# A change to a kernel

A Trainium2 kernel in raw Bass. Each change is traced through the code before it is run; then its result is given, and at the end why.

## The inputs

From the reference program:

~~~python
D_MODEL = 1024
BATCH = 1
SEQ = 128
DEPTH = 2
DEC_BATCH = 1
DEC_SEQ = 512
PAST_LEN = 128
GRID_W = 64
EPS = 1e-6
Q_BLOCK = 128
DA_H = 4
DA_HD = 64
DA_W = DA_H * 2 * DA_HD
ROPE_BASE = 10000.0
SSM_H = 8
SSM_P = 64
SSM_G = 2
SSM_HG = SSM_H // SSM_G
SSM_N = 128
SSM_DI = SSM_H * SSM_P
SSM_CHUNK = 128
CONV_W = 5
CONV_CH = SSM_DI + 2 * SSM_G * SSM_N
NA_H = 8
NA_HD = 64
NA_W = NA_H * NA_HD
WIN_R = 8
WIN_C = 16
QB_C = 16
IN_SIZES = (DA_W, DA_W, DA_W, SSM_DI, CONV_CH, 2 * SSM_H, NA_W, NA_W, NA_W)
IN_W = 3 * DA_W + SSM_DI + CONV_CH + 2 * SSM_H + 3 * NA_W
N_EXPERTS = 32
TOP_K = 4
EXPERT_FF = 128
SHARED_FF = 256
ROUTE_SCALE = 2.5
kernel_name = "hybrid_diffusion_trunk_step"
~~~

The reference program's inputs, by name, type and shape:

~~~text
x_prompt: float32 [1, 128, 1024]
x_sample: float32 [1, 512, 1024]
c: float32 [1, 1024]
cache_da_k: float32 [1, 2, 4, 128, 2, 64]
cache_da_v: float32 [1, 2, 4, 128, 128]
cache_na_k: float32 [1, 2, 8, 128, 64]
cache_na_v: float32 [1, 2, 8, 128, 64]
state_ssm_f: float32 [1, 2, 8, 64, 128]
state_ssm_b: float32 [1, 2, 8, 64, 128]
c_ctx: float32 [1024]
w_ada: float32 [2, 1024, 6144]
b_ada: float32 [2, 6144]
g_pre1: float32 [2, 1024]
g_post1: float32 [2, 1024]
g_pre2: float32 [2, 1024]
g_post2: float32 [2, 1024]
w_in: float32 [2, 1024, 4624]
w_gate: float32 [2, 1024, 3072]
da_lambda: float32 [2, 4, 64]
da_subln: float32 [2, 128]
ssm_conv_w: float32 [2, 5, 1024]
ssm_conv_b: float32 [2, 1024]
ssm_dt_bias: float32 [2, 2, 8]
ssm_a_log: float32 [2, 2, 8]
ssm_d: float32 [2, 8]
ssm_norm: float32 [2, 512]
na_rpb: float32 [2, 8, 15, 31]
w_br_da: float32 [2, 512, 1024]
w_br_ssm: float32 [2, 512, 1024]
w_br_na: float32 [2, 512, 1024]
w_out: float32 [2, 1024, 1024]
w_router: float32 [2, 1024, 32]
b_router: float32 [2, 32]
w_e_gate: float32 [2, 32, 1024, 128]
w_e_up: float32 [2, 32, 1024, 128]
w_e_down: float32 [2, 32, 128, 1024]
w_s_gate: float32 [2, 1024, 256]
w_s_up: float32 [2, 1024, 256]
w_s_down: float32 [2, 256, 1024]
~~~

## The kernel

This version passes the check below. Parts that the changes do not touch are left out, as marked.

~~~python
import math
from contextlib import ExitStack
import concourse.bass as bass
import numpy as np
from concourse import mybir
F32 = mybir.dt.float32
ALU = mybir.AluOpType
ACT = mybir.ActivationFunctionType
AX = mybir.AxisListType
P = 128
D = 1024
KT = D // P
DEPTH = 2
CTX = 128
LAT = 512
TOK = CTX + LAT
TILES = TOK // P
# ... lines 18 to 35 left out
SEC = 512
# ... lines 37 to 39 left out
UNROLL = 2
# ... lines 41 to 44 left out
PER_TURN = UNROLL * GRAIN
MAX_TURNS = 2 * TOK // PER_TURN + GROUPS
TABLE = UNROLL * MAX_TURNS + 2
# ... lines 48 to 70 left out
def shape_constants():
# ... lines 72 to 79 left out
    base = np.concatenate([m.astype(np.float32) for m in
# ... lines 81 to 103 left out
    return {"k_iota": iota, "k_base": base, "k_rope": rope, "k_mask": mask.reshape(P, -1), "k_lam": lam, "k_fold": fold}
class Link:
    def __init__(self, sem):
        self.sem, self.n = sem, 0
# ... lines 108 to 125 left out
def load_section(cx, sp, L, i, first=False):
# ... lines 127 to 137 left out
    if kind == "ada":
        fm(w["w_ada"], which * SEC, (which + 1) * SEC, wide)
    elif kind == "in":
        fm(w["w_in"], OFF[which], OFF[which] + SEC, wide)
    elif kind == "gate":
        fm(w["w_gate"], which * SEC, (which + 1) * SEC, wide)
    elif kind == "br":
        src = w[{"a": "w_br_da", "s": "w_br_ssm", "n": "w_br_na"}[which]]
        sp.dma_start(slot.rearrange("p (k n) -> p k n", k=4),
                     src[bass.ds(L, 1)].rearrange("l (k p) n -> p (l k) n", p=P)).then_inc(lay.ring_full[s], 16)
    elif kind == "out":
        sp.dma_start(wide, w["w_out"][bass.ds(L, 1), :, which * SEC:(which + 1) * SEC].rearrange(
            "l (k p) n -> p (l k) n", p=P)).then_inc(lay.ring_full[s], 16)
    elif kind == "shared_up":
        fm(w["w_s_gate"], 0, SFF, wide[:, :, 0:SFF])
        fm(w["w_s_up"], 0, SFF, wide[:, :, SFF:2 * SFF])
def load_behind(cx, sp, L, a, b):
    for i in range(AT[L][a] + SLOTS, min(AT[L][b] + SLOTS + 1, len(SECTIONS[L]))):
        load_section(cx, sp, L, i)
def section_ready(cx, pe, key):
    i = AT[cx.L][key]
    pe.wait_ge(cx.ring_full[i % SLOTS], full_count(cx.L, i))
    return cx.ring[:, i % SLOTS, :]
def project_fm(cx, pe, wide, c, lat, ctx, hT=None, kt_n=KT):
    hT = cx.hT if hT is None else hT
    for k in range(kt_n):
        pe.matmul(lat, wide[:, k, c], hT[:, k, CTX:TOK], start=(k == 0), stop=(k == kt_n - 1))
    for k in range(kt_n):
        last = pe.matmul(ctx, wide[:, k, c], hT[:, k, 0:CTX], start=(k == 0), stop=(k == kt_n - 1))
    return last
def project_tm(cx, pe, wide, t, out):
# ... lines 169 to 174 stand in the diff
        self.slot, self.tmp, self.row = slot, tmp, row
        self.loaded, self.mm, self.out = cx.sem(name + "_loaded"), cx.sem(name + "_mm"), cx.sem(name + "_out")
        self.fold_mm, self.fold_out = cx.sem(name + "_fold_mm"), cx.sem(name + "_fold_out")
        self.stored = [cx.sem(f"{name}_stored{b}") for b in range(2)]
        self.row_stored = cx.sem(name + "_row_stored")
    def is_gate(self, i):
        return 0 <= i < len(self.which) and self.which[i] // 2 not in MOD_OF
    def gates_to(self, i):
        return sum(self.is_gate(j) for j in range(i))
    def stores_to(self, i):
        return 32 * sum(not self.is_gate(j) for j in range(i % 2, i, 2))
    def load(self, eng, i):
        if i < len(self.which):
            a = self.which[i] * SEC
            eng.dma_start(self.slot[:, :].rearrange("p (k n) -> p k n", k=KT),
                          self.cx.w["w_ada"][self.L, :, a:a + SEC].rearrange("(p k) n -> p k n", k=KT)).then_inc(
                self.loaded, 16)
    def products(self, pe, i):
        if not 0 <= i < len(self.which):
            return
        pe.wait_ge(self.loaded, 16 * (i + 1))
        if i >= len(self.banks):
            pe.wait_ge(self.out, i - len(self.banks) + 1)
        for k in range(KT):
            j = k % 4
            ins = pe.matmul(self.cx.ps[32 * j:32 * j + 32, self.banks[i % len(self.banks)], :], self.cx.csT[:, k, :],
                            self.slot[:, k * SEC:(k + 1) * SEC], start=(k < 4), stop=(k >= 4))
# ... lines 202 to 214 left out
    def take(self, act, i):
# ... lines 216 to 225 left out
        if not self.is_gate(i):
# ... lines 227 to 229 left out
            for g in range(2):
                act.dma_start(to[g, :, half * SEC:(half + 1) * SEC], self.tmp[g:P:32, i % 2, :]).then_inc(
                    self.stored[i % 2], 16)
    def take_fold(self, act, i):
# ... lines 234 to 242 left out
        act.dma_start(self.cx.gate_rows[self.L, section // 3, :, half * SEC:(half + 1) * SEC], self.row).then_inc(
# ... lines 244 to 310 left out
def stage_first(nc, cx):
    w = cx.w
    L = 0
    with ExitStack() as st:
        def sb(name, shape):
            return st.enter_context(nc.sbuf_tensor(name, shape, F32))
        x = sb("first_x", [P, TILES, D])
        xn = sb("first_xn", [P, TILES, D])
        craw = sb("first_c", [P, 2, KT])
        tmp = sb("first_t", [P, 4, SEC])
        ms = sb("first_ms", [P, 3, TILES])
        mods = Mods(sb("first_mods", [P, 184]))
        sem = cx.sem
        ps = cx.ps
        block = st.enter_context(nc.Block())
        @block.sync
        def _(sp):
            sp.dma_start(craw[:, 0, :], w["c_ctx"].rearrange("(p k) -> p k", k=KT)).then_inc(sem("c_in"), 16)
            sp.dma_start(craw[:, 1, :], w["c"].rearrange("o (p k) -> (o p) k", k=KT)).then_inc(sem("c_in"), 16)
            load_section(cx, sp, L, 0, first=True)
            load_x(cx, sp, L, x, sem("x_loaded"))
            for i in range(1, SLOTS):
                load_section(cx, sp, L, i, first=True)
            for i in range(2):
                sp.dma_start(mods.bias[:, i, :], w["b_ada"][L, i * D:(i + 1) * D].rearrange(
                    "(p k) -> p k", k=KT)).then_inc(sem("mods_in"), 16)
            sp.dma_start(mods.gain, w["g_pre1"][L].rearrange("(p k) -> p k", k=KT)).then_inc(sem("mods_in"), 16)
            for i in range(SLOTS, 2 * SLOTS):
# ... lines 339 to 344 stand in the diff
                for k in range(KT):
                    j = k % 4
                    ins = pe.matmul(ps[32 * j:32 * j + 32, i, :], cx.csT[:, k, :], wide[:, k * SEC:(k + 1) * SEC],
                                    start=(k < 4), stop=(k >= 4))
                ins.then_inc(sem("ada_mm"), 1)
                pe.wait_ge(sem("ada_mm"), i + 1)
                pe.sem_inc(cx.ring_free, 1)
            for s in range(2):
                pe.wait_ge(sem("ada_out"), 2 * s + 2)
                for k in range(KT):
                    c = (s * KT + k) * 2
                    ins = pe.matmul(ps[:, 4, c:c + 2], tmp[:, 2 * s:2 * s + 2, :].rearrange("p b n -> p (b n)")[:, k:D:KT],
                                    cx.fold[:, 0:2], start=True, stop=True)
            ins.then_inc(sem("ada_turned"), 1)
            pe.wait_ge(sem("xn_ready"), TILES)
            pe.wait_ge(sem("mods_known"), 1)
            for k in range(KT):
                if k >= 4:
                    pe.wait_ge(sem("h_lat_ready"), k - 3)
                    pe.wait_ge(sem("h_ctx_ready"), k - 3)
                for t in range(TILES):
                    out = ps[:, 4 + k % 4, 0:P] if t == 0 else ps[:, k % 4, tok(t - 1)]
                    ins = pe.transpose(out, xn[:, t, k:D:KT], cx.ident)
# ... lines 368 to 415 left out
def stage_ssm(nc, cx, L):
    w = cx.w
    sem = cx.sem
    LE, GT, GE, LT, ONES = cx.le, cx.gt, cx.ge, cx.lt, cx.ones
    with ExitStack() as st:
# ... lines 421 to 448 left out
        ps = cx.ps
        ada = AdaJob(cx, "ada_s", 0, (4, 5, 10, 11, 6, 7, 8, 9), (7,), 5, cx.mixT[:, :, :].rearrange("p a b -> p (a b)")[
            :, 0:KT * SEC], mt[:, 2, :, :].rearrange("p (b h) s -> p b (h s)", b=2),
# ... lines 452 to 485 left out
        def _(pe):
            pe.wait_ge(sem("ssm_conv_in"), 48)
            pe.transpose(ps[:, 7, 0:52], rows[:, :], cx.ident[0:52, 0:52]).then_inc(sem("cols_turned"), 1)
# ... lines 489 to 524 left out
            def turn_xb(t):
# ... lines 526 to 528 left out
                for m in range(4):
                    pe.transpose(ps[:, t % 2, m * P:(m + 1) * P], cv[m][:, conv_tile(t)], cx.ident)
                for m in range(2):
                    ins = pe.transpose(ps[:, 2 + t % 2, m * P:(m + 1) * P], cv[4 + m][:, conv_tile(t)], cx.ident)
                ins.then_inc(sem("xs_turned"), 1)
            def turn_h0(d):
                pe.wait_ge(sem("h0_loaded"), 32)
                for m in range(4):
                    ins = pe.transpose(ps[:, d, m * P:(m + 1) * P], am[:, 4 * d + m, :], cx.ident)
# ... lines 538 to 546 left out
            def turn_final(n):
                pe.wait_ge(sem("ds_used"), n + 1)
                for m in range(4):
                    ins = pe.transpose(ps[:, 2 + n, m * P:(m + 1) * P], tmp[:, m * P:(m + 1) * P], cx.ident)
# ... lines 551 to 623 left out
            def segments(n):
                pe.wait_ge(sem("am_ready"), n + 1)
                if n:
                    pe.wait_ge(sem("seg_exp"), n)
# ... lines 628 to 638 left out
                        ins = pe.matmul(ps[:, 3, h * 64:(h + 1) * 64], mt[:, (2 * t + d) % 3, h, :],
                                        xdt[:, t % 2, d, h * 64:(h + 1) * 64], start=(d == 0), stop=(d == 1))
                ins.then_inc(sem("y_mm"), 1)
            for t in range(TILES):
                if t:
                    pe.wait_ge(sem("cb_out"), t)
                for g in range(SSM_G):
                    ins = pe.matmul(ps[:, 0, g * P:(g + 1) * P], cv[4 + g][:, conv_tile(t)], cv[6 + g][:, conv_tile(t)],
                                    start=True, stop=True)
                ins.then_inc(sem("cb_mm"), 1)
                segments(2 * t)
                if t:
                    gate_lat(2 + t)
                    within(t - 1)
                segments(2 * t + 1)
                if t:
                    gate_ctx(2 + t)
                    pe.wait_ge(sem("y_done"), t)
                    for d in range(2):
                        for g in range(SSM_G):
                            ins = pe.matmul(ps[:, 4 + d, g * 256:(g + 1) * 256], cv[6 + g][:, conv_tile(t)],
                                            state[d][:, t - 1, g * 256:(g + 1) * 256], start=True, stop=True)
                    ins.then_inc(sem("yoff_mm"), 1)
# ... lines 662 to 667 stand in the diff
                    pe.wait_ge(sem("ossm_lat"), m - 1)
                    pe.wait_ge(sem("ossm_ctx"), m - 1)
                for t in range(TILES):
                    out = ps[:, 2 + m % 2, 0:P] if t == 0 else ps[:, m % 2, tok(t - 1)]
                    ins = pe.transpose(out, xs[:, t, m * P:(m + 1) * P], cx.ident)
                ins.then_inc(sem("ossm_turned"), 1)
        @block.scalar
        def _(act):
            def lat_out(m):
                act.wait_ge(sem("xb_mm"), m + 1)
                if m >= 4:
                    act.wait_ge(sem("conv_done"), m - 3)
                act.activation(xp[:, m % 4, 4 + CTX:4 + TOK], ps[:, m % 2, :], ACT.Copy).then_inc(
                    sem("xb_lat_out"), 1)
            def conv_silu(m):
                act.wait_ge(sem("conv_done"), m + 1)
                act.activation(cv[m][:, 2:XPW - 2], cv[m][:, 2:XPW - 2], ACT.Silu).then_inc(sem("xb_silu"), 1)
            def z_out(t):
                act.wait_ge(sem("z_mm"), t + 1)
                act.activation(sz[:, t, :], ps[:, 4 + t % 2, :], ACT.Silu).then_inc(sem("z_out"), 1)
            def xs_out(t):
                act.wait_ge(sem("xs_turned"), t + 1)
                act.activation(xs[:, t, :], ps[:, t % 2, :], ACT.Copy).then_inc(sem("xs_out"), 1)
# ... lines 691 to 774 left out
            for t in range(TILES):
                for d in range(2):
# ... lines 777 to 780 left out
                    act.activation(mt[:, n % 3, :, :].rearrange("p h s -> p (h s)"),
                                   ps[:, 1:3, :].rearrange("p b s -> p (b s)"), ACT.Exp).then_inc(sem("seg_exp"), 1)
# ... lines 783 to 834 left out
        def _(dve):
# ... lines 836 to 912 left out
            for t in range(TILES):
# ... lines 914 to 921 left out
                for d in range(2):
                    n = 2 * t + d
                    dve.wait_ge(sem("seg_exp"), n + 1)
# ... lines 925 to 942 left out
                    y = xs[:, t, g * 256:(g + 1) * 256]
                    ins = dve.tensor_scalar(y, y, st2[:, 2, 2 * t + g:2 * t + g + 1], None, ALU.mult)
            ins.then_inc(sem("y_normed"), 1)
            for m in range(4):
                dve.wait_ge(sem("ossm_turned"), m + 1)
                dve.tensor_scalar(cx.oT[:, m, 0:CTX], ps[:, 2 + m % 2, 0:P], nrm[:, m:m + 1], None, ALU.mult).then_inc(
                    sem("ossm_ctx"), 1)
def stage_mix_s(nc, cx, L):
    sem = cx.sem
    ps = cx.ps
    with ExitStack() as st:
        block = st.enter_context(nc.Block())
        @block.sync
        def _(sp):
            load_behind(cx, sp, L, ("br", "s"), ("br", "s"))
        @block.tensor
        def _(pe):
            wide = section_ready(cx, pe, ("br", "s")).rearrange("p (k n) -> p k n", k=4)
            for m in range(KT):
                b = 2 * (m % 4)
                if m >= 4:
                    pe.wait_ge(sem("mix_s_out"), m - 3)
                project_fm(cx, pe, wide, slice(m * P, (m + 1) * P), ps[:, b, :], ps[:, b + 1, 0:P], cx.oT, 4).then_inc(
# ... lines 966 to 971 stand in the diff
                b = 2 * (m % 4)
                to = cx.mixT[:, m, :]
                dve.wait_ge(sem("mix_s_mm"), m + 1)
                dve.scalar_tensor_tensor(out=to[:, CTX:TOK], in0=to[:, CTX:TOK], scalar=1.0, in1=ps[:, b, :],
                                         op0=ALU.add, op1=ALU.mult)
                dve.scalar_tensor_tensor(out=to[:, 0:CTX], in0=to[:, 0:CTX], scalar=1.0, in1=ps[:, b + 1, 0:P],
                                         op0=ALU.add, op1=ALU.mult).then_inc(sem("mix_s_out"), 1)
HALF = TOK // 2
KH = KT // 2
def stage_mix(nc, cx, L, n, branch, g0):
    sem = cx.sem
    ps = cx.ps
    BR = 4
    PRODUCTS = ("p1", "p2", "p6", "p7", "p5", "p4", "p3")
    PAIRS = KT // 2
    first, second = slice(0, HALF), slice(HALF, TOK)
    with ExitStack() as st:
        def sb(name, shape):
            return st.enter_context(nc.sbuf_tensor(f"{name}{n}_{L}", shape, F32))
        gate = sb("mix_gate", [P, 2, 2, TOK])
        prod = sb("mix_prod", [P, 2, TOK])
        T = sb("mix_T", [P, 4, KH, HALF])
        S = sb("mix_S", [P, 2, 4, KH, P])
# ... lines 995 to 999 left out
        def name(s):
            return sem(f"mix{n}_{s}")
        def bank(q, i):
# ... lines 1003 to 1012 left out
        def _(pool):
            for q in range(PAIRS):
# ... lines 1015 to 1025 left out
        def _(pe):
            def product(q, i, left, right, free=None):
                if free:
                    pe.wait_ge(name(free[0]), free[1])
                for k in range(KH):
                    ins = pe.matmul(ps[:, bank(q, i), 0:HALF], left[:, k, :], right[:, k, :], start=(k == 0),
                                    stop=(k == KH - 1))
                ins.then_inc(name(PRODUCTS[i]), 1)
            def gates(q):
# ... lines 1035 to 1046 left out
                product(q, 3, s3, T[:, 2], before and ("c12", q))
                product(q, 4, s1, T[:, 0], ("u2", q + 1))
                if q == 0:
                    pe.wait_ge(name("turned"), 4)
                product(q, 5, a22, T[:, 3], ("c11", q + 1))
                pe.wait_ge(name("sums"), 4 * q + 4)
                product(q, 6, s4, h22, ("u2", q + 1))
                if q == 1:
                    pe.wait_ge(name("p3"), q + 1)
                    pe.sem_inc(cx.ring_free, 1)
            def branches(q):
                wb = section_ready(cx, pe, ("br", branch)).rearrange("p (k n) -> p k n", k=4)
                if q:
                    pe.wait_ge(name("gated"), 2 * q)
                for c in range(2):
                    for x, half in enumerate((first, second)):
                        for k in range(4):
                            ins = pe.matmul(ps[:, BR + 2 * c + x, 0:HALF], wb[:, k, (2 * q + c) * P:(2 * q + c + 1) * P],
                                            cx.oT[:, k, half], start=(k == 0), stop=(k == 3))
                ins.then_inc(name("branch_mm"), 1)
            branches(0)
            gates(0)
            for q in range(1, PAIRS):
                gates(q)
                branches(q)
            pe.wait_ge(name("p3"), PAIRS)
# ... lines 1073 to 1078 stand in the diff
                b = q % 2
                act.wait_ge(name("c11"), q + 1)
                act.activation(gate[:, b, 0, first], gate[:, b, 0, first], ACT.Tanh, scale=0.5)
                act.wait_ge(name("c22"), q + 1)
                act.activation(gate[:, b, 1, second], gate[:, b, 1, second], ACT.Tanh, scale=0.5)
                act.wait_ge(name("c21"), q + 1)
                act.activation(gate[:, b, 1, first], gate[:, b, 1, first], ACT.Tanh, scale=0.5)
                act.wait_ge(name("c12"), q + 1)
                act.activation(gate[:, b, 0, second], gate[:, b, 0, second], ACT.Tanh, scale=0.5).then_inc(
                    name("sig"), 1)
        @block.vector
        def _(dve):
            step = cx.vlink
            dve.tensor_tensor(T[:, 0], h12, h11, ALU.subtract).then_inc(name("turned"), 1)
            dve.wait_ge(name("turned"), 1)
            dve.tensor_tensor(T[:, 1], h22, T[:, 0], ALU.subtract).then_inc(name("turned"), 1)
            dve.tensor_tensor(T[:, 2], h22, h12, ALU.subtract).then_inc(name("turned"), 1)
            dve.wait_ge(name("turned"), 2)
            dve.tensor_tensor(T[:, 3], h21, T[:, 1], ALU.subtract).then_inc(name("turned"), 1)
            def gates(q):
                b = q % 2
                out = [ps[:, bank(q, i), 0:HALF] for i in range(7)]
                dve.wait_ge(name("p2"), q + 1)
                dve.tensor_copy(u4, out[0]).then_inc(name("p1_out"), 1)
# ... lines 1103 to 1117 left out
                dve.tensor_tensor(gate[:, b, 0, second], out[6], u4, ALU.add).then_inc(name("c12"), 1)
# ... lines 1119 to 1130 left out
            for q in range(1, PAIRS):
                merge(q - 1)
                gates(q)
            merge(PAIRS - 1)
def stage_da(nc, cx, L):
    w = cx.w
    sem = cx.sem
    ps = cx.ps
    KW = TOK + PAST
    units = [(t, h) for t in range(TILES) for h in range(DA_H)]
    with ExitStack() as st:
# ... lines 1142 to 1161 left out
        if L + 1 < DEPTH:
            ada = AdaJob(cx, "ada_d", L + 1, (0, 1, 2, 3, 6, 7, 4, 5), (6,), 7, sb("da_ada_w", [P, KT * SEC]),
                         cx.late[:, 0:2, 0:SEC], cx.late[0:2, 2, 0:SEC])
# ... lines 1165 to 1193 left out
        def _(pe):
# ... lines 1195 to 1235 left out
            for h in range(DA_H):
                ins = pe.transpose(ps[:, 0, h * P:(h + 1) * P], stage[:, h, :], cx.ident)
            ins.then_inc(sem("da_kc_turned"), 1)
            for h in range(DA_H):
                ins = pe.transpose(ps[:, 1, h * P:(h + 1) * P], kT[:, h, 0:CTX], cx.ident)
# ... lines 1241 to 1260 left out
                        pe.matmul(ps[:, b[m] + 1, 0:320], q[m], k[m][:, CTX + 320:CTX + 640], start=True,
                                  stop=True).then_inc(sem("da_scores"), 1)
            def turn(u):
                pe.wait_ge(sem("da_a_ready"), u + 1)
                keys = 1 if units[u][0] == 0 else 5
                for c in range(1, keys):
                    pe.transpose(ps[:, 6, (c - 1) * P:c * P], e[:, u % 2, 0, c * P:(c + 1) * P], cx.ident)
                if u:
                    pe.wait_ge(sem("da_o_out"), u)
                pe.transpose(ps[:, 7, 0:P], e[:, u % 2, 0, 0:P], cx.ident).then_inc(sem("da_turned"), 1)
            def values(u):
                t, h = units[u]
                pe.wait_ge(sem("da_aT_out"), u + 1)
                keys = 1 if t == 0 else 5
                for c in range(keys):
                    ins = pe.matmul(ps[:, 7, 256:384], aT[:, c, :], v[:, c + (t > 0), h * P:(h + 1) * P],
                                    start=(c == 0), stop=(c == keys - 1))
                ins.then_inc(sem("da_o_mm"), 1)
            pe.wait_ge(sem("da_cache_v"), 16)
            scores(0)
            for u in range(len(units)):
                if u + 1 < len(units):
                    scores(u + 1)
                if u:
# ... lines 1285 to 1290 stand in the diff
                    pe.wait_ge(sem("oda_lat"), h - 1)
                    pe.wait_ge(sem("oda_ctx"), h - 1)
                for t in range(TILES):
                    out = ps[:, 2 + h % 2, 0:P] if t == 0 else ps[:, h % 2, tok(t - 1)]
                    ins = pe.transpose(out, o[:, t, h * P:(h + 1) * P], cx.ident)
                ins.then_inc(sem("oda_turned"), 1)
        @block.scalar
        def _(act):
            ada.load(act, 0)
            for n in range(8):
                act.wait_ge(sem("da_mm"), n + 1)
                dst = qT if n < 4 else kT
                act.activation(dst[:, n % 4, -LAT:], ps[:, n % 2, :], ACT.Copy,
                               scale=DA_HD ** -0.5 if n < 4 else 1.0).then_inc(sem("da_lat_out"), 1)
                if n == 7:
                    ada.take_fold(act, 6)
                ada.take(act, n)
            ada.take_fold(act, 7)
            ada.settle(act)
            act.wait_ge(sem("da_small"), 64)
            act.wait_ge(sem("da_lam_sums"), 1)
            act.activation(ls[:, 2:4], ls[:, 0:2], ACT.Exp).then_inc(sem("da_lam_exp"), 1)
            for t in range(TILES):
                act.wait_ge(sem("da_v_mm"), t + 1)
# ... lines 1315 to 1439 left out
def stage_na(nc, cx, L):
    w = cx.w
    sem = cx.sem
    ps = cx.ps
# ... lines 1444 to 1446 left out
    with ExitStack() as st:
# ... lines 1448 to 1465 left out
        if L + 1 < DEPTH:
            ada = AdaJob(cx, "ada_n", L + 1, (8, 9, 10, 11), (4,), 5, sb("na_ada_w", [P, KT * SEC]),
                         cx.late[:, 0:2, 0:SEC], cx.late[0:2, 2, 0:SEC])
# ... lines 1469 to 1474 left out
        def _(sp):
# ... lines 1476 to 1490 left out
            for t in range(1, TILES):
                sp.wait_ge(sem("na_v_out"), t + 1)
# ... lines 1493 to 1511 left out
        def _(pe):
            wide = section_ready(cx, pe, ("in", "nv")).rearrange("p (k n) -> p k n", k=KT)
            for t in range(TILES):
                if t >= 2:
                    pe.wait_ge(sem("na_v_out"), t - 1)
                project_tm(cx, pe, wide, t, ps[:, 6 + t % 2, :]).then_inc(sem("na_v_mm"), 1)
            pe.wait_ge(sem("na_v_mm"), TILES)
            pe.sem_inc(cx.ring_free, 1)
            for n in range(8):
                q, m = n < 4, n % 4
                wide = section_ready(cx, pe, ("in", "nq" if q else "nk")).rearrange("p (k n) -> p k n", k=KT)
                if n >= 2:
                    pe.wait_ge(sem("na_lat_out"), n - 1)
                    pe.wait_ge(sem("na_ctx_out"), n - 1)
                c = slice(m * P, (m + 1) * P)
                project_fm(cx, pe, wide, c, ps[:, n % 2, :], ps[:, 2 + n % 2, 0:P]).then_inc(sem("na_mm"), 1)
                if n % 2 == 0:
                    ada.products(pe, n // 2)
                if n in (5, 7):
                    ada.fold(pe, 2 + n // 7)
                if m == 3:
                    pe.wait_ge(sem("na_mm"), n + 1)
                    pe.sem_inc(cx.ring_free, 1)
            pe.wait_ge(sem("na_cache_k"), 16)
            pe.wait_ge(sem("na_lat_out"), 8)
            pe.wait_ge(sem("na_ctx_out"), 8)
            for c in range(4):
                ins = pe.transpose(ps[:, 0, c * P:(c + 1) * P],
                                   stage[:, 2 * c:2 * c + 2, :].rearrange("p h d -> p (h d)"), cx.ident)
            ins.then_inc(sem("na_kc_turned"), 1)
# ... lines 1542 to 1550 stand in the diff
                if g >= 2:
                    if units[2 * g - 4][0] == 0:
                        pe.wait_ge(sem("na_exp"), 2 * g - 2)
                    else:
                        pe.wait_ge(sem("na_s_read"), 2 * g - 2 - NA_H)
                c = h // 2
                q = [qT[64 * x:64 * x + 64, c, tok(b)] for x in range(2)]
                k = [kT[64 * x:64 * x + 64, c, :] for x in range(2)]
                out = [ps[:, 2 * (g % 2) + x, :] for x in range(2)]
                if b == 0:
                    for x in range(2):
                        pe.matmul(out[x][:, 0:CTX], q[x], k[x][:, 0:CTX], start=True, stop=True).then_inc(
                            sem("na_scores"), 1)
                else:
                    j = b - 1
                    for x in range(2):
                        pe.matmul(out[x][:, 0:NKEY], q[x],
                                  grid(k[x][:, CTX + PAST:KW])[:, :, col0(j):col0(j) + WCOLS], start=True, stop=True)
                    for x in range(2):
                        pe.matmul(out[x][:, NKEY:ALLK], q[x], k[x][:, CTX:CTX + PAST], start=True,
                                  stop=True).then_inc(sem("na_scores"), 1)
            def turn(u):
                pe.wait_ge(sem("na_exp"), u + 1)
                if u >= 2:
                    pe.wait_ge(sem("na_pT_out"), u - 1)
                for c in range(1 if units[u][0] == 0 else 3):
                    ins = pe.transpose(ps[:, 4 + u % 2, c * P:(c + 1) * P], pr[:, u % 2, c * P:(c + 1) * P], cx.ident)
# ... lines 1578 to 1594 left out
            def output(b):
# ... lines 1596 to 1598 left out
                for c in range(4):
                    ins = pe.transpose(ps[:, 7, c * P:(c + 1) * P], o[:, b % 2, c * P:(c + 1) * P], cx.ident)
# ... lines 1601 to 1615 left out
        def _(act):
            ada.load(act, 0)
            for t in range(TILES):
                act.wait_ge(sem("na_v_mm"), t + 1)
                dst = v0[:, 0, :] if t == 0 else vlo[:, t - 1, :]
                act.activation(dst, ps[:, 6 + t % 2, :], ACT.Copy).then_inc(sem("na_v_out"), 1)
# ... lines 1622 to 1727 left out
def stage_tail(nc, cx, L, m, x):
    w = cx.w
    sem = cx.sem
    ps = cx.ps
    with ExitStack() as st:
# ... lines 1733 to 1785 left out
        def at(n, i):
            return i * UNROLL + n
        @block.sync
        def _(sp):
# ... lines 1790 to 1820 left out
            for s in range(GROUPS):
# ... lines 1822 to 1825 left out
                if s >= 2:
                    passed = turns(sp, s - 2)
                    sp.wait_ge(sem("tile_up"), passed * UNROLL)
                for c in range(LANES):
                    load_up(s, c, which[c])
                if s >= 2:
                    sp.wait_ge(sem("tile_down"), passed * UNROLL)
# ... lines 1833 to 1835 left out
        def _(pool):
# ... lines 1837 to 1866 left out
            with pool.Fori(0, count) as i:
                for n in range(2, UNROLL + 2):
                    gather(n, i)
                    scatter(n - 2, i)
            for b in range(2):
                pool.wait_ge(sem(f"y_stored{b}"), count * (16 * UNROLL // 2) + 16)
            pool.wait_ge(sem("xg_ready1"), count * (16 * UNROLL // 2) + 16)
            pool.wait_ge(sem("xg_ready0"), count * (16 * UNROLL // 2) + 16)
            pool.sem_inc(sem("pool_go"), 1)
        @block.tensor
        def _(pe):
# ... lines 1878 to 1886 left out
            def turn_norm(t):
# ... lines 1888 to 1891 left out
                for k in range(KT):
                    ins = pe.transpose(ps[:, 4 + k // 4, (k % 4) * P:(k % 4 + 1) * P], xn[:, t, k:D:KT], cx.ident)
# ... lines 1894 to 1903 left out
            def rows_low(t):
# ... lines 1905 to 1907 left out
                for k in range(4):
                    ins = pe.transpose(ps[:, 6, k * P:(k + 1) * P], cx.hT[:, k, tok(t)], cx.ident)
                ins.then_inc(sem("rows_low_turned"), 1)
            def rows_high(t):
                pe.wait_ge(sem("h_high"), t + 1)
                pe.wait_ge(sem("rows_low_out"), t + 1)
                for k in range(4):
                    ins = pe.transpose(ps[:, 6, k * P:(k + 1) * P], cx.hT[:, 4 + k, tok(t)], cx.ident)
# ... lines 1916 to 1934 left out
            rows_low(TILES - 1)
            sh = section_ready(cx, pe, ("shared_up", 0)).rearrange("p (k n) -> p k n", k=KT)
            def shared(c, up):
                a = up * SFF + c * P
                b = 4 * c
                return project_fm(cx, pe, sh, slice(a, a + P), ps[:, b + up, :], ps[:, b + 2, up * P:(up + 1) * P])
            pe.wait_ge(sem("mixed_out"), TILES)
            shared(0, 0)
            rows_high(TILES - 1)
            pe.wait_ge(sem("mask_ready"), 1)
            for t in range(TILES):
                out = ps[:, 7, t * NE:(t + 1) * NE]
                for b in range(t):
                    pe.matmul(out, cx.ones, mask[:, b, :], start=(b == 0), stop=False)
                pe.matmul(out, cx.lt, mask[:, t, :], start=(t == 0), stop=True)
            for b in range(TILES):
                ins = pe.matmul(ps[:, 7, TILES * NE:(TILES + 1) * NE], cx.ones, mask[:, b, :], start=(b == 0),
                                stop=(b == TILES - 1))
            ins.then_inc(sem("rank_mm"), 1)
            shared(0, 1).then_inc(sem("shared_mm"), 1)
            pe.wait_ge(sem("ids_ready"), 1)
            for j in range(2):
                ins = pe.transpose(ps[0:1, 7, j * P:(j + 1) * P], ids[:, j:j + 1], cx.ident)
# ... lines 1958 to 1963 stand in the diff
                                stop=(n == N_CHOICE - 1))
            ins.then_inc(sem("table_mm"), 1)
            shared(1, 1).then_inc(sem("shared_mm"), 1)
            pe.wait_ge(sem("shared_mm"), 2)
            pe.sem_inc(cx.ring_free, 1)
            pe.sem_inc(sem("slots_free"), 1)
            def turn(n, i=0):
                b = n % 2
                pe.wait_ge(sem(f"xg_ready{b}"), i * (16 * UNROLL // 2) + 16 * (n // 2 + 1))
                if n:
                    pe.wait_ge(sem("xT_low"), at(n, i))
                    pe.wait_ge(sem("xT_high"), at(n, i))
                for k in range(KT):
                    ins = pe.transpose(ps[:, k // 4, (k % 4) * P:(k % 4 + 1) * P], xg[:, b, k * P:(k + 1) * P],
                                       cx.ident)
                ins.then_inc(sem("x_turned"), 1)
            def up(n, i, s):
                b = n % 2
                pe.wait_ge(sem("xT_low"), at(n + 1, i))
                pe.wait_ge(sem("xT_high"), at(n + 1, i))
                for k in range(KT):
                    for c in range(LANES):
                        rows = slice(c * GRAIN, (c + 1) * GRAIN)
# ... lines 1987 to 1990 left out
            def turn_hidden(n, i):
                b = n % 2
                pe.wait_ge(sem("tile_hid"), at(n + 1, i))
                pe.transpose(ps[:, 2 + b, 2 * P:3 * P], hid[:, b, :], cx.ident).then_inc(sem("hid_turned"), 1)
            def down(n, i, s):
                b = n % 2
                pe.wait_ge(sem("hidT_out"), at(n + 1, i))
                pe.wait_ge(sem("y_low"), at(n + 1, i))
                pe.wait_ge(sem("y_high"), at(n + 1, i))
                for h in range(2):
                    for c in range(LANES):
                        rows = slice(c * GRAIN, (c + 1) * GRAIN)
                        ins = pe.matmul(ps[rows, 4 + 2 * b + h, :], hidT[:, b, rows],
                                        slots[LANES * (s % 2) + c][1][:, h * SEC:(h + 1) * SEC], start=True, stop=True)
                ins.then_inc(sem("tile_down"), 1)
            pe.wait_ge(sem("shared_hid"), 1)
            turn(0)
            pe.wait_ge(sem("experts_known"), 1)
            pe.wait_ge(sem("shared_hid"), 2)
            first = 0
            for s in range(GROUPS):
                last = turns(pe, s)
                pe.wait_ge(sem(f"up_full{s % 2}"), 2 * LANES * 16 * (s // 2 + 1))
                with pe.Fori(first, last) as i:
                    for n in range(UNROLL):
                        up(n, i, s)
                        turn(n + 1, i)
                        turn_hidden(n, i)
                        if n == 0:
# ... lines 2020 to 2025 stand in the diff
                act.wait_ge(sem("rows_low_turned"), t + 1)
                act.activation(xn[:, t, 0:SEC], ps[:, 6, :], ACT.Copy).then_inc(sem("rows_low_out"), 1)
            def modulate(t):
                act.wait_ge(sem("n2_turned"), t + 1)
                if t == 0:
                    act.wait_ge(sem("mods_known"), 1)
                for k in range(4):
                    g = min(t, 1)
                    ins = act.activation(cx.hT[:, k, tok(t)], ps[:, 4, k * P:(k + 1) * P], ACT.Identity,
                                         scale=cx.mod_scale[:, 1, k, g:g + 1], bias=cx.mod_shift[:, 1, k, g:g + 1])
                ins.then_inc(sem("h_low"), 1)
            for t in range(TILES):
                b = 2 * (t % 2)
                act.wait_ge(sem("mixed_mm"), t + 1)
                if t == 0:
                    act.wait_ge(sem("mods_known"), 1)
                act.activation(xn[:, t, :].rearrange("p (b n) -> p b n", b=2), ps[:, b:b + 2, :], ACT.Square,
                               accum_out=ms[:, 0, t:t + 1]).then_inc(sem("mixed_sq"), 1)
                act.wait_ge(sem("mixed_sq"), t + 1)
                act.activation(ms[:, 1, t:t + 1], ms[:, 0, t:t + 1], ACT.Sqrt, scale=1.0 / D,
                               bias=cx.eps4[:, :]).then_inc(sem("mixed_rms"), 1)
                if t >= 2:
                    rows_low(t - 2)
# ... lines 2049 to 2068 left out
            def turned(n, i=0):
# ... lines 2070 to 2072 left out
                act.activation(xT[:, n % 2, 0:4, :].rearrange("p k s -> p (k s)"), ps[:, 0, :], ACT.Copy).then_inc(
                    sem("xT_low"), 1)
# ... lines 2075 to 2090 left out
            with act.Fori(0, count) as i:
                for n in range(UNROLL):
# ... lines 2093 to 2097 left out
                    act.wait_ge(sem(f"y_stored{b}"), i * (16 * UNROLL // 2) + 16 * (n // 2 + 1))
                    act.activation(y[:, b, 0:SEC], ps[:, 4 + 2 * b, :], ACT.Copy).then_inc(sem("y_low"), 1)
        @block.vector
        def _(dve):
# ... lines 2102 to 2110 left out
            def rows_high(t):
                dve.wait_ge(sem("rows_high_turned"), t + 1)
                dve.tensor_copy(xn[:, t, SEC:D], ps[:, 6, :]).then_inc(sem("rows_high_out"), 1)
# ... lines 2114 to 2258 left out
            with dve.Fori(0, count) as i:
                for n in range(UNROLL):
# ... lines 2261 to 2264 left out
                    dve.wait_ge(sem(f"y_stored{b}"), i * (16 * UNROLL // 2) + 16 * (n // 2 + 1))
                    dve.tensor_copy(y[:, b, SEC:D], ps[:, 5 + 2 * b, :]).then_inc(sem("y_high"), 1)
def stage_combine(nc, cx, L, m, x):
    sem = cx.sem
    ps = cx.ps
    BUFS = 8
    more = L + 1 < DEPTH
    with ExitStack() as st:
# ... lines 2273 to 2282 left out
        xn = spare[:, TILES * D:2 * TILES * D].rearrange("p (t d) -> p t d", d=D)
        block = st.enter_context(nc.Block())
        @block.tensor
        def _(pe):
            def turn_norm(t):
                pe.wait_ge(sem("n1_ready"), t + 1)
                if t:
                    pe.wait_ge(sem("n1_mod"), t)
                for k in range(KT):
                    ins = pe.transpose(ps[:, 6 + k // 4, (k % 4) * P:(k % 4 + 1) * P], xn[:, t, k:D:KT], cx.ident)
                ins.then_inc(sem("n1_turned"), 1)
            for t in range(TILES):
                if t >= 3:
                    pe.wait_ge(sem("co_first"), t - 2)
                for h in range(2):
                    for c in range(2):
                        pe.matmul(ps[:, 2 * (t % 3) + h, :], m.hsh[:, c, tok(t)], m.wsd[:, c, h * SEC:(h + 1) * SEC],
                                  start=(c == 0), stop=False)
                n = t * TOP_K
                if t == 0:
                    pe.wait_ge(sem("co_diag"), 1)
                pe.wait_ge(sem(f"yg_ready{n % BUFS}"), 16 * (n // BUFS + 1))
                for h in range(2):
                    ins = pe.matmul(ps[:, 2 * (t % 3) + h, :], diag[:, t, :], yg[:, n % BUFS, h * SEC:(h + 1) * SEC],
                                    start=False, stop=True)
                ins.then_inc(sem("co_mm"), 1)
# ... lines 2309 to 2314 stand in the diff
                act.wait_ge(sem("x2_ready"), t + 1)
                act.activation(junk[:, t, :], x[:, t, :], ACT.Square, accum_out=fs[:, 3, t:t + 1]).then_inc(
                    sem("n1_sq"), 1)
                act.wait_ge(sem("n1_sq"), t + 1)
                act.activation(fs[:, 4, t:t + 1], fs[:, 3, t:t + 1], ACT.Sqrt, scale=1.0 / D,
                               bias=cx.eps[:, :]).then_inc(sem("n1_rms"), 1)
                act.wait_ge(sem("n1_rstd"), t + 1)
                act.activation(xn[:, t, :], x[:, t, :], ACT.Copy, scale=fs[:, 5, t:t + 1]).then_inc(sem("n1_ready"), 1)
                act.wait_ge(sem("n1_turned"), t + 1)
                g = min(t, 1)
                for k in range(KT):
                    ins = act.activation(cx.hT[:, k, tok(t)], ps[:, 6 + k // 4, (k % 4) * P:(k % 4 + 1) * P],
                                         ACT.Identity, scale=cx.mod_scale[:, 0, k, g:g + 1],
                                         bias=cx.mod_shift[:, 0, k, g:g + 1])
                ins.then_inc(sem("n1_mod"), 1)
            for t in range(TILES):
                act.wait_ge(sem("co_done"), t + 1)
                act.activation(junk[:, t, :], acc[:, t, :], ACT.Square, accum_out=fs[:, 0, t:t + 1]).then_inc(
                    sem("co_sq"), 1)
                act.wait_ge(sem("co_sq"), t + 1)
                act.activation(fs[:, 1, t:t + 1], fs[:, 0, t:t + 1], ACT.Sqrt, scale=1.0 / D,
                               bias=cx.eps[:, :]).then_inc(sem("co_rms"), 1)
                if more and t:
# ... lines 2338 to 2361 left out
        def _(dve):
# ... lines 2363 to 2369 left out
            for t in range(TILES):
                ins = dve.tensor_scalar(diag[:, t, :], cx.ident, m.gates[:, 0, t:t + 1], None, ALU.mult)
# ... lines 2372 to 2381 left out
            for t in range(TILES):
                a = acc[:, t, :]
                for k in range(1, TOP_K):
                    n = t * TOP_K + k
                    dve.wait_ge(sem(f"yg_ready{n % BUFS}"), 16 * (n // BUFS + 1))
                    if k == 1:
                        dve.wait_ge(sem("co_mm"), t + 1)
                        dve.sem_inc(sem("yg_used"), 1)
                        dve.scalar_tensor_tensor(out=a.rearrange("p (h n) -> p h n", h=2),
# ... lines 2391 to 2393 left out
                                                 op0=ALU.mult, op1=ALU.add).then_inc(sem("co_first"), 1)
                        dve.wait_ge(sem("co_first"), t + 1)
# ... lines 2396 to 2400 left out
                        dve.wait_ge(sem("yg_used"), n + 1)
                    if more and k == 2 and t >= 2:
                        norm(t - 2)
                dve.sem_inc(sem("co_done"), 1)
                if t:
                    finish(t - 1)
            finish(TILES - 1)
            if more:
                for t in range(TILES - 2, TILES):
                    norm(t)
def trunk(nc, w, outs):
    cx = Cx()
    cx.layer = 0
    cx.w = w
    (cx.y_prompt, cx.y_sample, cx.new_da_k, cx.new_da_v, cx.new_na_k, cx.new_na_v, cx.new_ssm_f,
     cx.new_ssm_b) = outs
    cx.v_scratch = nc.dram_tensor("v_scratch", [LAT, 512], F32, kind="Internal").ap()
    cx.h_rows = nc.dram_tensor("h_rows", [TOK, D], F32, kind="Internal").ap()
    cx.y_rows = nc.dram_tensor("y_rows", [TOP_K * TOK + 4, D], F32, kind="Internal").ap()
    cx.gate_rows = nc.dram_tensor("gate_rows", [DEPTH, 2, 2, D], F32, kind="Internal").ap()
    cx.mod_parts = nc.dram_tensor("mod_parts", [DEPTH, 4, 8, D], F32, kind="Internal").ap()
    cx.rpb_scratch = nc.dram_tensor("rpb_scratch", [DEPTH * NA_H, RPB_ROW], F32, kind="Internal").ap()
    with ExitStack() as st:
# ... lines 2424 to 2429 stand in the diff
        cx.ring = sb("ring", [P, SLOTS, 4096])
        cx.hT = sb("hT", [P, KT, TOK])
        cx.mod_scale = sb("mod_scale", [P, 2, KT, 2])
        cx.mod_shift = sb("mod_shift", [P, 2, KT, 2])
        cx.csT = sb("csT", [P, KT, 32])
        cx.ps = st.enter_context(nc.psum_tensor("ps", [P, 8, 512], F32))
        cx.ident, cx.rot, cx.le, cx.gt, cx.ge, cx.lt, cx.ones = (base[:, n * P:(n + 1) * P] for n in range(7))
        half_sems = {}
        def sem(name):
            if name not in half_sems:
                half_sems[name] = cx.half.enter_context(nc.semaphore(f"{name}_{cx.layer}"))
            return half_sems[name]
        cx.lay = []
        for L in range(DEPTH):
            lay = Cx()
            lay.ring_full = [st.enter_context(nc.semaphore(f"ring_full{n}_{L}")) for n in range(SLOTS)]
            lay.ring_free = st.enter_context(nc.semaphore(f"ring_free_{L}"))
            lay.vlink = Link(st.enter_context(nc.semaphore(f"vector_step_{L}")))
            cx.lay.append(lay)
        def clear_half():
            for s in half_sems.values():
                nc.sync.sem_clear(s)
            half_sems.clear()
            nc.all_engine_barrier()
            cx.half.close()
        cx.sem = sem
# ... lines 2456 to 2458 left out
        with ExitStack() as once:
# ... lines 2460 to 2462 left out
            def _(sp):
                sp.dma_start(base[:, :], w["k_base"]).then_inc(setup, 16)
# ... lines 2465 to 2536 left out
~~~

## The check

Each version is built for the chip and then run in the instruction-level simulator with its race detector on. The run must end, and the outputs must be finite and agree with the reference within bounds. A version can fail by a data race, a semaphore race, a deadlock, NaN or inf, wrong values, a read of memory that it has not written, or a refusal by the build. The simulator fills memory that was never written with NaN and refuses most reads of bytes that still belong to an earlier tile.

## Change 1, to the kernel above

~~~diff
--- before.py
+++ after.py
@@ -169,6 +169,9 @@
     for k in range(KT):
         last = pe.matmul(out, cx.hT[:, k, tok(t)], wide[:, k, :], start=(k == 0), stop=(k == KT - 1))
     return last
+def idle_products(cx, pe, bank, n):
+    for _i in range(n):
+        pe.matmul(cx.ps[:, bank, :], cx.ident, cx.base[:, 0:SEC], start=True, stop=True)
 class AdaJob:
     def __init__(self, cx, name, L, which, banks, fold_bank, slot, tmp, row):
         self.cx, self.L, self.which, self.banks, self.fold_bank = cx, L, which, banks, fold_bank
@@ -339,6 +342,7 @@
                 load_section(cx, sp, L, i)
         @block.tensor
         def _(pe):
+            idle_products(cx, pe, 7, 34)
             pe.wait_ge(sem("c_silu"), 1)
             for i in range(4):
                 wide = section_ready(cx, pe, ("ada", i))
@@ -662,6 +666,8 @@
             within(TILES - 1)
             gate_lat(7)
             gate_ctx(7)
+            pe.wait_ge(sem("seg_exp"), 2 * TILES)
+            idle_products(cx, pe, 2, 10)
             pe.wait_ge(sem("y_normed"), 1)
             for m in range(4):
                 if m >= 2:
@@ -966,6 +972,8 @@
                     sem("mix_s_mm"), 1)
             pe.wait_ge(sem("mix_s_mm"), KT)
             pe.sem_inc(cx.ring_free, 1)
+            pe.wait_ge(sem("mix_s_out"), KT - 3)
+            idle_products(cx, pe, 0, 9)
         @block.vector
         def _(dve):
             for m in range(KT):
@@ -1073,6 +1081,8 @@
             pe.wait_ge(name("branch_mm"), PAIRS)
             for _i in range(2):
                 pe.sem_inc(cx.ring_free, 1)
+            pe.wait_ge(name("c12"), PAIRS)
+            idle_products(cx, pe, 0, 3 if n == 0 else 9)
         @block.scalar
         def _(act):
             for q in range(PAIRS):
@@ -1285,6 +1295,7 @@
                     values(u - 1)
                 turn(u)
             values(len(units) - 1)
+            idle_products(cx, pe, 6, 15)
             pe.wait_ge(sem("da_normed"), 1)
             for h in range(DA_H):
                 if h >= 2:
@@ -1542,9 +1553,10 @@
             for c in range(4):
                 ins = pe.transpose(ps[:, 1, c * P:(c + 1) * P], kT[:, c, 0:CTX], cx.ident)
             ins.then_inc(sem("na_kc_turned"), 1)
+            pe.wait_ge(sem("na_v_out"), TILES)
+            idle_products(cx, pe, 6, 9)
             pe.wait_ge(sem("na_kc_out"), 1)
             pe.wait_ge(sem("na_k_staged"), 1)
-            pe.wait_ge(sem("na_v_out"), TILES)
             pe.wait_ge(sem("na_cache_v"), 16)
             def scores(g):
                 b, h = units[2 * g]
@@ -1958,6 +1970,7 @@
             ins.then_inc(sem("ids_turned"), 1)
             pe.wait_ge(sem("rows_high_out"), TILES)
             shared(1, 0)
+            idle_products(cx, pe, 3, 9)
             pe.wait_ge(sem("place_ready"), 1)
             for n in range(N_CHOICE):
                 ins = pe.matmul(ps[:, 3, 0:TABLE], place[:, n, :], where[:, n, :], start=(n == 0),
@@ -2020,6 +2033,8 @@
                             pe.wait_ge(sem(f"down_full{s % 2}"), LANES * 16 * (s // 2 + 1))
                         down(n, i, s)
                 first = last
+            pe.wait_ge(sem("xT_low"), last * UNROLL + 1)
+            idle_products(cx, pe, 0, 14)
         @block.scalar
         def _(act):
             def rows_low(t):
@@ -2309,6 +2324,8 @@
             if more:
                 for t in range(TILES):
                     turn_norm(t)
+                    pe.wait_ge(sem("co_first"), 3)
+                    idle_products(cx, pe, 4, 11)
         @block.scalar
         def _(act):
             def norm(t):
@@ -2424,6 +2441,7 @@
         def sb(name, shape):
             return st.enter_context(nc.sbuf_tensor(name, shape, F32))
         base = sb("base", [P, 7 * P])
+        cx.base = base
         cx.fold = sb("fold", [P, 32])
         cx.eps = sb("eps", [P, 1])
         cx.eps4 = sb("eps4", [P, 1])
~~~

### Trace

**Step 1. The hunks.**
- A helper, `idle_products`, writes n products `cx.ident` by `cx.base[:, 0:SEC]` into one full PSUM bank. No semaphore is touched.
- `stage_first`: 34 products into bank 7, at the head of the tensor queue.
- `stage_ssm`: a wait `seg_exp` >= 10, then 10 products into bank 2.
- `stage_mix_s`: a wait `mix_s_out` >= 5, then 9 into bank 0.
- `stage_mix`: a wait `c12` >= 4, then 3 or 9 into bank 0.
- `stage_da`: 15 into bank 6, no new wait.
- `stage_na`: the wait `na_v_out` >= 5 moves up two lines, then 9 into bank 6.
- `stage_tail`: 9 into bank 3 before `place_ready`; at the end a wait `xT_low` >= `last * UNROLL + 1`, then 14 into bank 0.
- `stage_combine`: inside the `turn_norm` loop, a wait `co_first` >= 3, then 11 into bank 4.
- `trunk`: `cx.base = base`.

**Step 2. The helper's operands.** `base` is [128, 896] F32 and the slice takes columns 0 to 511. The stationary operand is 128 by 128, the moving one 128 by 512, and the output 512 fp32, exactly one 2 KiB bank, which is the Trainium skill's limit for one matmul (PSUM page). Both operands start at partition 0. `start=True` clears written-bits over that whole bank on all quadrants, so an accumulation group left open in the same bank would lose its sum. That must be checked at each call, besides readers on other engines. Between the helper's products and the other matmuls no order is missing: they take all 128 rows, so no second row tile of their mode can write beside them, and the TensorE page states that matmuls start and complete in program order.

**Step 3. Is `base` filled before the first call?** The write is `sp.dma_start(base[:, :], w["k_base"]).then_inc(setup, 16)`, inside the `once` scope. The waits on `setup` lie in the omitted lines 2465 to 2536. The new read comes earlier than any previous tensor read in `stage_first`, where `cx.fold` and `cx.ident` came after `ada_out` and `xn_ready`. The printed lines show the load in a scope of its own before the stages, and no line that leaves it in flight. This stays as a residual doubt. The name `cx.base` is set before any stage and `base` is otherwise kept only through its slices.

**Step 4. `stage_first`, bank 7.** The ada products go to banks 0 to 3 and the turned columns to bank 4. Bank 7 is next written by the tensor engine at k=3, t=0 (`4 + k % 4`). Its reader follows that transpose. No earlier reader in this stage exists, and no group is open.

**Step 5. `stage_ssm`, bank 2.** Segments write banks 1 and 2; the scalar engine reads `ps[:, 1:3, :]` and raises `seg_exp` once per (t, d). TILES is 5: the first trip n=0 gives 1, n=5 gives 6, the last n=9 gives 10. The new wait asks for 10, so every exponential has read bank 2. Does anything later use it? `cb` uses 0, `within` bank 3, `yoff` 4 and 5; the ada job has 7 and 5. `turn_final` uses 2 and 3; its calls are in omitted lines, but `segments` already overwrites bank 2. The banks of `gate_lat` and `gate_ctx` are not printed; the loop's other banks leave 6 and 7. Next, the m=0 transpose puts t=0 into bank 2 on the same queue, with `ossm_turned` after it.

**Step 6. `stage_mix_s`, bank 0.** `b = 2 * (m % 4)` is 0 at m=0 and m=4. The vector engine raises `mix_s_out` after the second of two operations per m; m=4 makes it 5. KT - 3 is 5. Bank 0's last reader is therefore done, while m=5, 6, 7 are in banks 2 to 7. The bound is tight and correct.

**Step 7. `stage_mix`, bank 0.** The body of `bank` is omitted. Branches hold banks 4 to 7, so seven products share 0 to 3. The waits fit a rotation 7q+i mod 4: product 3 waits for `c12` of the previous q, whose reader takes `out[6]`; product 4 waits for `u2`, following `out[0]`. At q=3, product 3 is number 24, bank 0. Could its reader come after `c12`? The scalar engine consumes c11, c22, c21, c12 in that order, and `c12` on `out[6]` is the last printed line of `gates`. The vector queue is strict FIFO, so `c12` at 4 covers the earlier reads. `merge(3)` may still run, but it concerns the branch banks. No cycle arises: `c12` depends on `p3`, issued before.

**Step 8. `stage_da`, bank 6.** No wait was added, so what orders the reads of `turn(19)`? That turn puts chunks 1 to 4 in bank 6. `values(19)` waits `da_aT_out` >= 20 and then reads `aT[:, c, :]` for all five chunks, so the evacuation is complete before that product, and the idle products follow it. The scores' banks cannot include 6 while `turn` writes it; the output transposes use 0 to 3. The ada job's bank 6 products belong to the earlier projections.

**Step 9. `stage_na`, bank 6.** Values for t=0, 2, 4 lie in bank 6, read by scalar activations raising `na_v_out` to 5. The wait now precedes the idle products. Does moving it early block anything? Those activations follow only `ada.load` and `na_v_mm`, all already issued. The remaining three waits still precede `scores`. Ada uses 4 and 5, the cache transposes 0 and 1.

**Step 10. `stage_tail`, bank 3.** Mixed tiles at t=1 and 3 used banks 2 and 3; `mixed_out` >= 5 was waited for before `shared(0, 0)`, which reuses bank 2. `shared(1, 0)` writes banks 4 and 6, `shared(0, *)` banks 0, 1, 2, the ranks bank 7. So bank 3 has no live reader, and the table's own `start` at n=0 comes afterwards.

**Step 11. `stage_tail`, bank 0.** `turn(0)` leads to `xT_low` 1. In turn i, `turn(1, i)` and `turn(2, i)` add two: for i=0 it reaches 3, and for i=last-1 it reaches 2*last+1. `up(0, i)` already asks for 2i+1, the same scheme. The scalar loop's call of `turned` is omitted, but `up` and `turn` require one per transpose. The scalar engine alone reads bank 0; the vector half is bank 1. `last` is a value used after its loop already, as `first`, and `passed * UNROLL` shows such arithmetic in a wait.

**Step 12. `stage_combine`, bank 4.** `2 * (t % 3)` equals 4 only at t=2. `co_first` 3 marks that tile's read of both banks. All five `co_mm` are issued before this loop, so the wait cannot hold up its own producer. `turn_norm` uses 6 and 7; t=3 and 4 went to banks 0 to 3. Repetition at each t touches nothing else.

**Step 13. Weighing.** Each call finds its bank read out, and no open group or cycle was found. The riskiest new access is the overwrite of bank 0 at the end of `stage_tail`; `pe.wait_ge(sem("xT_low"), last * UNROLL + 1)` closes it with the exact final count. What remains open are the omitted setup waits, the omitted order inside `gates`, and the gate banks in `stage_ssm`. The forecast is that the version passes.

Verdict before the run: it passes the check (chance of passing: 88 in 100).

### Result

The version passed the check. It also gave the right result on a Trainium2 chip.

## Why change 1 passed

A near version deadlocked:

~~~text
DeadlockException: Deadlock detected!
simulate(): machine quiescent with 19 timeline(s) still parked — deadlock:
  core 0 I-8768: parked on SemWait { wait: SyncWait { sync_type: semaphore, id: 179, ant_name: Some("co_first_0"), wait_mode: sem_ge_imm, wait_value: Some(5), wait_reg: None }, receive_overhead_ns: 12 }
  core 0 I-8889: parked on SemWait { wait: SyncWait { sync_type: semaphore, id: 181, ant_name: Some("n1_turned_0"), wait_mode: sem_ge_imm, wait_value: Some(1), wait_reg: None }, receive_overhead_ns: 8 }
[cut]
~~~

From that version to this one:

~~~diff
--- before.py
+++ after.py
@@ -2323,8 +2323,8 @@
                 ins.then_inc(sem("co_mm"), 1)
             if more:
-                pe.wait_ge(sem("co_first"), TILES)
                 for t in range(TILES):
                     turn_norm(t)
-                    idle_products(cx, pe, 0, 11)
+                    pe.wait_ge(sem("co_first"), 3)
+                    idle_products(cx, pe, 4, 11)
         @block.scalar
         def _(act):
~~~

The easiest place to break is `pe.wait_ge(sem("co_first"), 3)` in `stage_combine`: both its value and its place after `turn_norm(t)`. The rule comes from the code and the message: a wait must not need increments that lie behind work still queued after it.

The near version put `pe.wait_ge(sem("co_first"), TILES)`, value 5, before all the `turn_norm` calls. Its message shows `co_first_0` parked at 5 and `n1_turned_0` parked at 1. The scalar engine's `norm` stops at `act.wait_ge(sem("n1_turned"), t + 1)`, and only the tensor engine's `turn_norm(0)`, queued behind the parked wait, raises it. Likely the vector engine was in turn held by the stopped scalar engine, through `finish` or `norm`; those bodies and the other parked timelines are not shown.

Now `turn_norm(0)` is issued first, so the scalar engine is released. Vector work reaches count 3 before it needs `norm(0)`: at t=2, `co_first` is raised at k=1, and `norm(t - 2)` follows at k=2.

Three suffices because the bank changed as well. `2 * (t % 3)` is 4 only at t=2, whereas bank 0 served t=0 and t=3 and needed 4. `turn_norm` writes banks 6 and 7.

The trace in hindsight. The pass was forecast, but the deadlock risk was closed by an insufficient reason. Step 12 decided the `stage_combine` hunk; its bank count is right.

Step 12 reaches a conclusion that holds for this version by a false inference, "so the wait cannot hold up its own producer". All five `co_mm` also precede the wait in the near version, which deadlocked. The true closing facts are that `turn_norm(0)` stands before the wait and that the vector loop raises `co_first` to 3 before `norm(0)`.

Step 13 ranked the end of `stage_tail` riskiest; the near run points to `stage_combine`.

Steps 3, 4, 5, 7, 8, 10, 11 and 12 rested partly on left-out lines. The pass settles step 13's open doubts for the check: the setup load, the order inside `gates` and the gate banks. The chip run gave the right result.

To carry over. When a wait is added to an engine's queue, follow its semaphore back through every engine that must advance to raise it, and check that none needs work queued behind the wait. A filler write should use a bank whose last reader finishes before that cycle closes.
